# A change to a kernel

A Trainium2 kernel in Tile. Each change is traced through the code before it is run; then its result is given, and at the end why.

## The inputs

From the reference program:

~~~python
D_MODEL = 1024
BATCH = 1
SEQ = 1024
DEPTH = 2
HEAD_DIM = 64
N_HEADS = D_MODEL // HEAD_DIM
INNER = N_HEADS * HEAD_DIM
ROT_DIM = HEAD_DIM // 4
ROPE_THETA = 500000.0
DSWA_GROUPS = ((128, 1), (512, 4), (2048, 16))
N_GROUPS = len(DSWA_GROUPS)
BLOCK = 128
N_MIXERS = 2
EPS = 1e-6
FOX_IN = 4 * INNER + N_HEADS
DSW_IN = 3 * N_GROUPS * INNER + INNER
kernel_name = "fox_dilated_swa_gated_hybrid"
_drawn_inputs = setup_inputs
def setup_inputs(seed: int = 0) -> dict:
    key = jax.random.key(seed)
    ks = jax.random.split(key, 13)
    n_fox = (DEPTH + 1) // N_MIXERS
    n_dsw = DEPTH // N_MIXERS
    f32 = jnp.float32
    x = jax.random.normal(ks[0], (BATCH, SEQ, D_MODEL), f32)
    offset = jax.random.randint(ks[1], (BATCH, 1), 0, 4096, dtype=jnp.int32)
    positions = offset + jnp.arange(SEQ, dtype=jnp.int32)[None, :]
    norm_g = 1.0 + 0.02 * jax.random.normal(ks[2], (DEPTH, D_MODEL), f32)
    fox_w_in = jax.random.normal(ks[3], (n_fox, D_MODEL, FOX_IN), f32) * D_MODEL ** -0.5
    fox_b_f = jax.random.uniform(ks[4], (n_fox, N_HEADS), f32, minval=1.0, maxval=4.0)
    fox_q_norm = 1.0 + 0.02 * jax.random.normal(ks[5], (n_fox, HEAD_DIM), f32)
    fox_k_norm = 1.0 + 0.02 * jax.random.normal(ks[6], (n_fox, HEAD_DIM), f32)
    fox_w_out = jax.random.normal(ks[7], (n_fox, INNER, D_MODEL), f32) * (2 * INNER) ** -0.5
    dsw_w_in = jax.random.normal(ks[8], (n_dsw, D_MODEL, DSW_IN), f32) * D_MODEL ** -0.5
    dsw_q_norm = 1.0 + 0.02 * jax.random.normal(ks[9], (n_dsw, N_GROUPS, HEAD_DIM), f32)
    dsw_k_norm = 1.0 + 0.02 * jax.random.normal(ks[10], (n_dsw, N_GROUPS, HEAD_DIM), f32)
    dsw_w_out = jax.random.normal(ks[11], (n_dsw, INNER, D_MODEL), f32) * (2 * INNER) ** -0.5
    return {"x": x, "positions": positions, "norm_g": norm_g,
            "fox_w_in": fox_w_in, "fox_b_f": fox_b_f, "fox_q_norm": fox_q_norm,
            "fox_k_norm": fox_k_norm, "fox_w_out": fox_w_out,
            "dsw_w_in": dsw_w_in, "dsw_q_norm": dsw_q_norm, "dsw_k_norm": dsw_k_norm,
            "dsw_w_out": dsw_w_out}
def setup_inputs(seed=0):
    import zlib
    import numpy as np
    out = dict(_drawn_inputs(seed))
    spreads = {}
    factors = {'norm_g': 8.0, 'fox_q_norm': 8.0, 'fox_k_norm': 8.0, 'dsw_q_norm': 8.0, 'dsw_k_norm': 8.0}
    for name, (base, spread) in spreads.items():
        noise = np.random.default_rng([zlib.crc32(name.encode()), seed]).standard_normal(out[name].shape)
        drawn = base * np.exp(spread * noise) if base else spread * noise
        out[name] = __import__('jax').numpy.asarray(drawn.astype(out[name].dtype))
    for name, factor in factors.items():
        out[name] = (out[name] * factor).astype(out[name].dtype)
    return out
~~~

## The kernel

This version passes the check below.

~~~python
import heapq
from contextlib import ExitStack
import numpy as np
import concourse.bass as bass
import concourse.tile as tile
from concourse import mybir
from concourse.masks import make_identity
from concourse._compat import with_exitstack
F32 = mybir.dt.float32
F32R = mybir.dt.float32r
F16 = mybir.dt.float16
BF16 = mybir.dt.bfloat16
I32 = mybir.dt.int32
AF = mybir.ActivationFunctionType
ALU = mybir.AluOpType
AX = mybir.AxisListType
PSUM = bass.MemoryType.PSUM
DRAM = bass.MemoryType.DRAM
P = 128
D = 1024
S = 1024
KT = D // P
NT = S // P
NH = 16
HD = 64
NHP = NH // 2
ROT = HD // 4
NG = 3
EPS = 1e-6
THETA = 500000.0
NEG = -1.0e30
BIG = 3.0e38
CB = 2
PARTS = ((0, 384), (384, 256), (640, 384))
N2 = 2 * CB
def tile_rows(g, t):
    if g == 0:
        return slice(t * P, (t + 1) * P, 1)
    if g == 1:
        z, b = t // 2, t % 2
        return slice(z + 512 * b, z + 512 * b + 4 * 127 + 1, 4)
    return slice(t, t + 8 * 127 + 1, 8)
def tile_cols(g, t):
    if g < 2:
        return slice(t * P, (t + 1) * P, 1)
    a = 2 * P * (t % 4) + t // 4
    return slice(a, a + 2 * 127 + 1, 2)
class Flow:
    def __init__(self):
        self.now = self.seq = 0
        self.heap = []
    def at(self, slot, fn):
        heapq.heappush(self.heap, (slot, self.seq, fn))
        self.seq += 1
    def tick(self):
        self.now += 1
        while self.heap and self.heap[0][0] <= self.now:
            heapq.heappop(self.heap)[2]()
    def drain(self):
        while self.heap:
            self.tick()
@with_exitstack
def trunk(ctx, tc, ins, out, cfg):
    nc = tc.nc
    if cfg["pin"]:
        ctx.enter_context(tc.manual_schedule(engines={mybir.EngineType.PE}))
    x, pos = ins["x"], ins["pos"]
    norm_g, gains, b_f = ins["norm_g"], ins["gains"], ins["b_f"]
    w_fox, w_dsw = ins["w_fox"], ins["w_dsw"]
    w_fgate, w_fo, w_gate, w_do = ([ins[f"{n}{i}"] for i in range(3)] for n in ("w_fgate", "w_fo", "w_gate", "w_do"))
    def pool(name, bufs, space=None):
        if space is None:
            return ctx.enter_context(tc.tile_pool(name=name, bufs=bufs))
        return ctx.enter_context(tc.tile_pool(name=name, bufs=bufs, space=space))
    const = pool("const", 1)
    w_p = pool("w", 1)
    sb = pool("sb", 2)
    sm = pool("sm", 4)
    ps_pj = pool("ps_pj", 3, PSUM)
    ps_s = pool("ps_s", 3, PSUM)
    ps_o = pool("ps_o", 2, PSUM)
    dram = pool("dram", 1, DRAM)
    flow = Flow()
    layer = {}
    def next_layer(bufs):
        if layer:
            layer["cm"].__exit__(None, None, None)
        layer["bufs"] = bufs
        layer["cm"] = tc.tile_pool(name="layer", bufs=1)
        layer["pool"] = layer["cm"].__enter__()
    def lay(shape, dtype, name, tag):
        return layer["pool"].tile(shape, dtype, name=name, tag=tag, bufs=layer["bufs"][tag])
    next_layer(cfg["l1"])
    y_d = dram.tile([S, D], F32, name="y_d")
    x1_d = dram.tile([D, S], F32, name="x1_d")
    xn_d = dram.tile([D, S], F32, name="xn_d")
    ss_d = dram.tile([S], F32, name="ss_d")
    c_d = dram.tile([NH, S], F32, name="c_d")
    gs_d = dram.tile([S, D], F32, name="gs_d")
    og_d = dram.tile([2, NHP, S, 132], F32, name="og_d")
    ident = const.tile([P, P], F32, name="ident")
    make_identity(nc, ident)
    band = const.tile([P, 2 * P], F32, name="band")
    nc.gpsimd.memset(band, 0.0)
    nc.gpsimd.affine_select(band, band, [[-1, 2 * P]], ALU.is_ge, NEG, base=P, channel_multiplier=1)
    nc.gpsimd.affine_select(band, band, [[1, 2 * P]], ALU.is_ge, NEG, base=0, channel_multiplier=-1)
    tri = band[:, P:]
    ident_b = const.tile([P, P], BF16, name="ident_b")
    nc.vector.tensor_copy(ident_b, ident)
    tri_b = const.tile([P, P], BF16, name="tri_b")
    nc.vector.tensor_copy(tri_b, tri)
    xh = const.tile([P, KT, S], F32R, name="xh")
    xl = const.tile([P, KT, S], F32R, name="xl")
    gr = const.tile([P, 4, 2, HD], F32, name="gr")
    sg = const.tile([P, 4], F32, name="sg")
    isg = const.tile([P, 4], F32, name="isg")
    ek = const.tile([P, 4], F32, name="ek")
    iek = const.tile([P, 4], F32, name="iek")
    def pow2_floor(dst, src):
        nc.vector.tensor_single_scalar(dst.bitcast(I32), src.bitcast(I32), 0x7F800000, ALU.bitwise_and)
    def gain_tables():
        gb = lay([P, 4, 2, HD], F32, name="gb", tag="ga")
        nc.sync.dma_start(gb, gains.partition_broadcast(P))
        nc.vector.scalar_tensor_tensor(gr[:, :, 1], gb[:, :, 0], HD ** -0.5, gb[:, :, 1], ALU.mult, ALU.mult)
        nc.vector.memset(gr[:, :, 0], 1.0)
        nc.vector.tensor_reduce(ek, gb[:, :, 1, :ROT], AX.X, ALU.max, apply_absolute_value=True)
        pow2_floor(ek, ek)
        nc.vector.tensor_scalar(ek, ek, 2.0 ** -60, 2.0 ** 60, ALU.max, ALU.min)
        nc.vector.reciprocal(iek, ek)
        for g in range(1, 4):
            nc.vector.tensor_scalar(gr[:, g, 1, :ROT], gb[:, g, 0, :ROT], ek[:, g : g + 1], HD ** -0.5, ALU.mult, ALU.mult)
            nc.vector.tensor_scalar(gr[:, g, 0, :ROT], gb[:, g, 1, :ROT], iek[:, g : g + 1], None, ALU.mult)
        nc.vector.tensor_reduce(sg, gr[:, :, 1], AX.X, ALU.max, apply_absolute_value=True)
        pow2_floor(sg, sg)
        nc.vector.tensor_scalar(sg, sg, 2.0 ** -8, 2.0 ** 12, ALU.max, ALU.min)
        nc.vector.reciprocal(isg, sg)
        for g in range(4):
            nc.vector.tensor_scalar(gr[:, g, 1], gr[:, g, 1], isg[:, g : g + 1], None, ALU.mult)
            nc.vector.tensor_scalar(gr[:, g, 0], gr[:, g, 0], sg[:, g : g + 1], None, ALU.mult)
    cs = const.tile([P, 24, ROT], F32, name="cs")
    sn = const.tile([P, 24, ROT], F32, name="sn")
    def rotary_tables():
        half = ROT // 2
        pi = sm.tile([P, 24], I32, name="rt_pi", bufs=1)
        nc.sync.dma_start(pi, pos)
        pf = sm.tile([P, 24], F32, name="rt_pf", bufs=1)
        nc.vector.tensor_copy(pf, pi)
        rt = lay([P, 5, 24, half], F32, name="rt", tag="ph")
        ang, hi, rnd, acc, tmp = (rt[:, i] for i in range(5))
        lo = ang
        for j in range(half):
            f = float(np.float32(THETA) ** np.float32(-(2.0 * j) / ROT))
            nc.vector.tensor_scalar(ang[:, :, j], pf, f, None, ALU.mult)
        inv = 1.0 / (2.0 * np.pi)
        c1 = float(np.floor(inv * 2.0 ** 14) / 2.0 ** 14)
        c2 = float(np.floor((inv - c1) * 2.0 ** 26) / 2.0 ** 26)
        c3 = float(np.float32(inv - c1 - c2))
        nc.vector.tensor_copy(hi.bitcast(F32R), ang)
        nc.vector.tensor_sub(lo, ang, hi)
        mg = 1.5 * 2.0 ** 23
        def wrap(t):
            nc.vector.tensor_scalar(rnd, t, mg, None, ALU.add)
            nc.vector.tensor_scalar(rnd, rnd, -mg, None, ALU.add)
            nc.vector.tensor_sub(t, t, rnd)
        nc.vector.tensor_scalar(acc, lo, c2 + c3, None, ALU.mult)
        nc.vector.scalar_tensor_tensor(acc, hi, c3, acc, ALU.mult, ALU.add)
        for src, cc in ((lo, c1), (hi, c2), (hi, c1)):
            nc.vector.tensor_scalar(tmp, src, cc, None, ALU.mult)
            wrap(tmp)
            nc.vector.tensor_add(acc, acc, tmp)
        wrap(acc)
        tp = float(np.nextafter(np.float32(2.0 * np.pi), np.float32(0)))
        nc.scalar.activation(sn[:, :, half:], acc, AF.Sin, scale=tp)
        nc.scalar.activation(sn[:, :, :half], acc, AF.Sin, scale=-tp)
        nc.vector.tensor_scalar(acc, acc, 0.25, None, ALU.add)
        wrap(acc)
        nc.scalar.activation(cs[:, :, :half], acc, AF.Sin, scale=tp)
        nc.vector.tensor_copy(cs[:, :, half:], cs[:, :, :half])
        exp_tables()
    def exp_tables():
        tc.keep_in_program_order(nc.scalar.preload_act_table_set("natural_log_exp_and_others"))
    gmax = const.tile([P, 2], F32, name="gmax")
    gmax2 = const.tile([P, 2], F32, name="gmax2")
    ones_f = sb.tile([P, P], F32, name="ones_f", tag="n2k", bufs=cfg["nb"])
    nc.vector.memset(ones_f, 1.0)
    ones = const.tile([P, P], F32R, name="ones")
    nc.vector.tensor_copy(ones, ones_f)
    under = {}
    turned = set()
    class Weights:
        def __init__(self, src, n, vcols=None, layer=0):
            self.src, self.n, self.vcols, self.layer = src, n, vcols, layer
            self.raw, self.slabs, self.vs = {}, [], None
            if vcols is not None:
                self.vm = sm.tile([P, KT // 2], F32, name="vm", tag="vm")
                self.vm2 = sm.tile([P, KT // 2], F32R, name="vm2", tag="vm2")
        def load(self, i, tag=None):
            if tag is None:
                self.raw[i] = w_p.tile([P, 2, 384], F32, name="raw", tag="raw", bufs=2)
            else:
                self.raw[i] = lay([P, 2, 384], F32, name="raw", tag=tag)
            nc.sync.dma_start(self.raw[i][:, :, : self.n], self.src[:, 2 * i : 2 * i + 2, :])
        def bound(self, i):
            if self.vcols is None:
                return
            nc.vector.tensor_reduce(self.vm[:, i : i + 1], self.raw[i][:, :, self.vcols], AX.XY, ALU.max, apply_absolute_value=True)
            if i == KT // 2 - 1:
                nc.vector.tensor_mul(self.vm2, self.vm, self.vm)
        def scale(self):
            if self.vcols is None:
                return
            ws = under["ps"][:, 384 : 384 + KT // 2]
            nc.tensor.matmul(ws, ones, self.vm2, start=True, stop=True)
            v1 = sm.tile([P, 1], F32, name="v1", tag="v1")
            nc.vector.tensor_reduce(v1, ws, AX.X, ALU.add)
            nc.vector.tensor_scalar(v1, v1, gmax2[:, self.layer : self.layer + 1], None, ALU.mult)
            e = v1.bitcast(I32)
            nc.vector.tensor_scalar(e, e, 1, 0x7FC00000, ALU.logical_shift_right, ALU.bitwise_and)
            nc.vector.tensor_scalar(e, e, float(127 << 22), None, ALU.add)
            nc.vector.tensor_single_scalar(e, e, 0x7F800000, ALU.bitwise_and)
            nc.vector.tensor_scalar(e, e, float(125 << 23), float(154 << 23), ALU.max, ALU.min)
            self.vs = sm.tile([P, 1], F32, name="vs", tag="vs")
            nc.vector.tensor_scalar(self.vs.bitcast(I32), e, -1.0, float(267 << 23), ALU.mult, ALU.add)
        def split(self, k, own=False):
            raw, n = self.raw[k // 2], self.n
            if "w2" in layer["bufs"] and k >= KT - 2:
                w = lay([P, 2, 384], F32R, name="w2", tag="w2")
            else:
                w = w_p.tile([P, 2, 384], F32R, name="w", tag="w", bufs=cfg["wbufs"])
            nc.scalar.copy(w[:, 0, :n], raw[:, k % 2, :n])
            eng = nc.vector if own or (cfg["wl"][self.layer] >> k) & 1 else nc.gpsimd
            eng.tensor_sub(w[:, 1, :n], raw[:, k % 2, :n], w[:, 0, :n].bitcast(F32))
            self.slabs.append(w)
        def ahead(self):
            s0 = flow.now
            for i in range(KT // 2):
                flow.at(s0 + cfg["wload"][i], lambda i=i: self.load(i))
                flow.at(s0 + cfg["wbound"][i], lambda i=i: self.bound(i))
            flow.at(s0 + cfg["wscale"], self.scale)
            for k in range(KT):
                flow.at(s0 + cfg["wsplit"][k], lambda k=k: self.split(k))
            return self
    def part(src, i, layer=0):
        return Weights(src[i], src[i].shape[2], None, layer)
    def project(w, cols):
        n = w.n
        ps = under["ps"] = ps_pj.tile([P, 512], F32, name="pj", tag="pj")
        for k in range(KT):
            for i, (a, j) in enumerate(((xh, 0), (xh, 1), (xl, 0))):
                nc.tensor.matmul(ps[:, :n], a[:, k, cols], w.slabs[k][:, j, :n], start=(k == 0 and i == 0), stop=(k == KT - 1 and i == 2))
            if k % 2:
                flow.tick()
        return ps
    def project_t(h, w, done):
        n = w.n // P
        todo = []
        for b in range(2):
            ms = [[m] for m in range(n)] if h else [list(range(n))]
            for mm in ms:
                for ks in [range(KT)] if h else [range(4), range(4, KT - 1), range(KT - 1, KT)]:
                    todo.extend((b, m, k) for m in mm for k in ks)
        s0 = flow.now
        ps = {}
        for i, (b, m, k) in enumerate(todo):
            if h == 0:
                assert all((t, (k > 3) + (k > 6)) in turned for t in range(4 * b, 4 * b + 4)), (b, k, turned)
            if k == 0:
                ps[m] = ps_pj.tile([P, 512], F32, name="pj", tag="pj")
            for x, (j, a) in enumerate(((0, xh), (0, xl), (1, xh))):
                nc.tensor.matmul(ps[m], w.slabs[k][:, j, m * P : (m + 1) * P], a[:, k, 512 * b : 512 * (b + 1)], start=(k == 0 and x == 0), stop=(k == KT - 1 and x == 2))
            if k == KT - 1:
                done(b, PARTS[h][0] // P + m, ps[m])
            while (flow.now - s0) * len(todo) < 4 * NT * (i + 1):
                flow.tick()
    def transpose_rows(row, k0, n, t):
        pt = ps_s.tile([P, 512], F32, name="pt", tag="s")
        for j in range(n):
            nc.tensor.transpose(pt[:, j * P : (j + 1) * P], row[:, j * P : (j + 1) * P], ident)
        pv = pt[:, : n * P].rearrange("p (k s) -> p k s", k=n)
        dh = xh[:, k0 : k0 + n, t * P : (t + 1) * P]
        with tc.high_priority(cfg["ph_"]):
            nc.scalar.copy(dh, pv)
            nc.vector.tensor_sub(xl[:, k0 : k0 + n, t * P : (t + 1) * P], pv, dh.bitcast(F32))
    def inv_sqrt(y, v, n, a):
        nc.scalar.activation(y, v, AF.Ln)
        nc.scalar.activation(y, y, AF.Exp, scale=-0.5)
        nc.vector.tensor_mul(a, y, y)
        nc.vector.scalar_tensor_tensor(a, a, -0.5, v, ALU.mult, ALU.mult)
        nc.vector.scalar_tensor_tensor(y, a, 1.5, y, ALU.add, ALU.mult)
    def load_gbc(layer):
        gbc = lay([P, D], F32, name="gbc", tag="ph")
        nc.sync.dma_start(gbc, norm_g[layer].partition_broadcast(P))
        gm = gmax[:, layer : layer + 1]
        nc.vector.tensor_reduce(gm, gbc, AX.X, ALU.max, apply_absolute_value=True)
        nc.vector.tensor_mul(gmax2[:, layer : layer + 1], gm, gm)
        nc.vector.tensor_scalar(gmax2[:, layer : layer + 1], gmax2[:, layer : layer + 1], 2.0 * D, None, ALU.mult)
    def heads_begin():
        u = sb.tile([P, 2, 4, HD], F32, name="u", tag="u", bufs=cfg["ub"])
        sq = sb.tile([P, 2, 4 * HD], F32, name="sq", tag="sq", bufs=cfg["qb"])
        return u, sq, {}
    def heads_tile(ps, gi, t, hd, vt, vs, eps):
        u, sq = hd[:2]
        nc.vector.tensor_mul(
            u[:, t % 2].rearrange("p (a b) d -> p a b d", a=2),
            ps[:, : 4 * HD].rearrange("p (a b d) -> p a b d", a=2, b=2),
            gr[:, gi].unsqueeze(2).broadcast_to([P, 2, 2, HD]),
        )
        nc.scalar.activation(sq[:, t % 2], ps[:, : 4 * HD], AF.Square)
        if t % 2:
            with tc.high_priority(cfg["ph_"]):
                heads_sums(ps, eps, hd)
        pv = ps[:, 256:384].rearrange("p (e d) -> p e d", e=2)
        nc.scalar.activation(vt[:, t, :, HD : 2 * HD], pv, AF.Copy, scale=vs)
        nc.vector.scalar_tensor_tensor(vt[:, t, :, :HD], pv, vs, vt[:, t, :, HD : 2 * HD], ALU.mult, ALU.subtract)
    def heads_sums(ps, eps, hd):
        sq, w = hd[1:]
        w["ss"], w["a"], w["y"] = (ps[:, 384 + 8 * i : 392 + 8 * i].rearrange("p (i b) -> p i b", i=2) for i in range(3))
        nc.vector.tensor_reduce(w["ss"], sq.rearrange("p i (b d) -> p i b d", d=HD), AX.X, ALU.add)
        v = w["v"] = sm.tile([P, 2, 4], F32, name="rs_v", tag="rs_v4")
        nc.vector.scalar_tensor_tensor(v, w["ss"], 1.0 / HD, eps.unsqueeze(2).broadcast_to([P, 2, 4]), ALU.mult, ALU.add)
    def heads_pair(gi, t, hd):
        u, sq, w = hd
        if gi > 0:
            half = ROT // 2
            ti = (gi - 1) * NT + t
            c = cs[:, ti : ti + 2].unsqueeze(2)
            s = sn[:, ti : ti + 2].unsqueeze(2)
            ra = sm.tile([P, 2, 4, ROT], F32, name="ra", tag="ra", bufs=2)
            rb = sm.tile([P, 2, 4, ROT], F32, name="rb", tag="rb", bufs=2)
            nc.gpsimd.tensor_mul(ra, u[:, :, :, :ROT], c.broadcast_to([P, 2, 4, ROT]))
            nc.gpsimd.tensor_mul(rb[:, :, :, :half], u[:, :, :, half:ROT], s[:, :, :, :half].broadcast_to([P, 2, 4, half]))
            nc.gpsimd.tensor_mul(rb[:, :, :, half:], u[:, :, :, :half], s[:, :, :, half:].broadcast_to([P, 2, 4, half]))
            nc.gpsimd.tensor_add(u[:, :, :, :ROT], ra, rb)
        v, a, y = w["v"], w["a"], w["y"]
        r = sm.tile([P, 2, 4], F32, name="rs_y", tag="rs_y4")
        nc.scalar.activation(r, v, AF.Ln)
        nc.scalar.activation(r, r, AF.Exp, scale=-0.5)
        nc.scalar.activation(a, r, AF.Square)
        nc.vector.scalar_tensor_tensor(a, a, -0.5, v, ALU.mult, ALU.mult)
        nc.vector.scalar_tensor_tensor(y, a, 1.5, r, ALU.add, ALU.mult)
        hl = sb.tile([P, 2, 6, 2, HD], F16, name="hl", tag="hl", bufs=cfg["hb"])
        nc.vector.tensor_mul(u, u, y.unsqueeze(3).broadcast_to([P, 2, 4, HD]))
        nc.scalar.copy(hl[:, :, :4, 0], u)
        nc.gpsimd.tensor_sub(hl[:, :, :4, 1], u, hl[:, :, :4, 0])
        nc.vector.tensor_copy(hl[:, :, 4:], hl[:, :, 2:4, ::-1])
        def turn():
            qk_t = lay([P, 12, P], F16, name="qk_t", tag="qk_t")
            nc.sync.dma_start_transpose(qk_t, hl.rearrange("p i a b d -> p (i a b d)"))
            return qk_t.rearrange("p (i a) s -> p i a s", i=2)
        return turn
    def key_runs(look):
        runs = []
        for j in look:
            if runs and j % 2 and runs[-1][0] == j - 1:
                runs[-1][1] = 2
            else:
                runs.append([j, 1])
        return runs
    def scores(s, qk, i, e, keys, more):
        c0 = 0
        for kk, j, cnt in keys:
            for h, blk in enumerate((2 + e, 4 + e)):
                nc.tensor.matmul(
                    s[:, c0 : c0 + cnt * P].rearrange("p (c s) -> p c s", c=cnt),
                    qk[:, i, blk],
                    kk[:, j : j + cnt, e],
                    start=(h == 0),
                    stop=(h == 1 and not more),
                    skip_group_check=True,
                )
            c0 += cnt * P
    def v_tile(vs):
        vt = lay([P, NT, 2, 129], F16, name="vt", tag="vt")
        nc.scalar.activation(vt[:, :, :, 128], vs.unsqueeze(2).broadcast_to([P, NT, 2]), AF.Copy)
        return vt
    def gates(src, w, nxt, rows, before=None, after=None):
        for h, (c0, n) in enumerate(PARTS):
            w2 = part(src, h + 1).ahead() if h < 2 else nxt().ahead()
            for t in range(NT):
                if h == 0 and before is not None:
                    before(t)
                pg = project(w, tile_cols(0, t))
                if w.n > n:
                    after(t, pg[:, n : w.n])
                ps = pg[:, :n]
                e = sb.tile([P, n], F32, name="ge", tag="n2k", bufs=cfg["nb"])
                nc.vector.tensor_scalar(e, ps, rows[:, 1, t : t + 1], 44.0, ALU.mult, ALU.min)
                nc.scalar.activation(e, e, AF.Exp)
                nc.scalar.activation(e, e, AF.Ln, bias=1.0)
                nc.scalar.activation(e, e, AF.Exp, scale=-1.0)
                nc.vector.scalar_tensor_tensor(e, e, rows[:, 0, t : t + 1], ps, ALU.mult, ALU.mult)
                nc.sync.dma_start(gs_d[t * P : (t + 1) * P, c0 : c0 + n], e)
            w = w2
        return w
    def p_transpose(ne, nk, exps, splits):
        ph = lay([P, ne, 2, nk], F16, name="ph", tag="ph")
        pt = lay([P, ne * 2 * nk // P, P], F16, name="ptt", tag="ptt")
        for p, acc in exps:
            nc.scalar.activation(p, p, AF.Exp, bias=acc, scale=-1.0)
        for e, cols, p, pool_l in splits:
            if cfg["ph"]:
                nc.scalar.copy(ph[:, e, 0, cols], p)
            else:
                nc.vector.tensor_copy(ph[:, e, 0, cols], p)
            (nc.gpsimd if pool_l else nc.vector).tensor_sub(ph[:, e, 1, cols], p, ph[:, e, 0, cols])
        nc.sync.dma_start_transpose(pt, ph.rearrange("p e a k -> p (e a k)"))
        return pt.rearrange("p (e a k) s -> p e a k s", a=2, e=ne)
    def pv(o, e, blocks, vt):
        n = len(blocks)
        for b, (hi, lo, j) in enumerate(blocks):
            nc.tensor.matmul(o[:, e, :], hi, vt[:, j, e, HD:], start=(b == 0), stop=False, skip_group_check=True)
            nc.tensor.matmul(o[:, e, :HD], hi, vt[:, j, e, :HD], start=False, stop=False, skip_group_check=True)
            nc.tensor.matmul(o[:, e, :], lo, vt[:, j, e, HD:], start=False, stop=(b == n - 1), skip_group_check=True)
    exp_tables()
    gt = const.tile([P, KT], F32, name="gt")
    rx = const.tile([P, 3, NT], F32, name="rx")
    xts = {}
    def load_xt(t, h):
        xts[t, h] = lay([P, 512], F32, name=f"xt{h}", tag="ga")
        nc.sync.dma_start(xts[t, h].rearrange("p (k s) -> p k s", k=4), ins["xt"][t, :, 4 * h : 4 * h + 4, :])
    def split_xt(t, h):
        xv = xts.pop((t, h)).rearrange("p (k s) -> p k s", k=4)
        pool = t > 1 and h
        (nc.gpsimd if pool else nc.vector).tensor_mul(xv, xv, gt[:, 4 * h : 4 * h + 4].unsqueeze(2).broadcast_to([P, 4, P]))
        dh = xh[:, 4 * h : 4 * h + 4, t * P : (t + 1) * P]
        if pool:
            nc.gpsimd.tensor_copy(dh, xv)
        else:
            nc.scalar.copy(dh, xv)
        nc.vector.tensor_sub(xl[:, 4 * h : 4 * h + 4, t * P : (t + 1) * P], xv, dh.bitcast(F32))
    xrs = {}
    def load_row(t):
        xrs[t] = lay([P, D], F32, name="xrow", tag="ptt")
        nc.sync.dma_start(xrs[t], x[t * P : (t + 1) * P, :])
    def row_factor(t):
        xr = xrs.pop(t)
        v = sm.tile([P, 3], F32, name="nv", tag="nv")
        nc.scalar.activation(xr, xr, AF.Square, accum_out=v[:, 1:2])
        nc.vector.tensor_scalar(v[:, 0:1], v[:, 1:2], 1.0 / D, EPS, ALU.mult, ALU.add)
        nc.vector.tensor_scalar(rx[:, 2, t : t + 1], v[:, 0:1], EPS, None, ALU.mult)
        inv_sqrt(rx[:, 0, t : t + 1], v[:, 0:1], 1, v[:, 2:3])
        nc.vector.tensor_scalar(rx[:, 1, t : t + 1], rx[:, 0, t : t + 1], -1.0, None, ALU.mult)
    w = part(w_fgate, 0)
    load_xt(0, 0)
    nc.sync.dma_start(gt, ins["norm_gt"])
    w.load(0)
    w.load(1)
    load_xt(0, 1)
    for i in range(2, KT // 2):
        w.load(i, "ph")
    for h in range(2):
        load_xt(1, h)
    for t in range(2):
        load_row(t)
    split_xt(0, 0)
    for k in range(KT):
        if k == 3:
            split_xt(0, 1)
        w.split(k, True)
    for h in range(2):
        split_xt(1, h)
    row_factor(0)
    def x_ready(t):
        if t + 2 < NT:
            for h in range(2):
                load_xt(t + 2, h)
            load_row(t + 2)
            for h in range(2):
                split_xt(t + 2, h)
        if t + 1 < NT:
            row_factor(t + 1)
        if t == 0:
            flow.at(36, lambda: load_gbc(0))
            flow.at(40, gain_tables)
    bfb = const.tile([P, NH], F32, name="bfb")
    nc.sync.dma_start(bfb, b_f.partition_broadcast(P))
    zt = lay([P, NT, NH], F32, name="zt", tag="p")
    def forget_logits(t, ps):
        nc.vector.scalar_tensor_tensor(zt[:, t], ps, rx[:, 0, t : t + 1], bfb, ALU.mult, ALU.add)
        if t < NT - 1:
            return
        a = lay([P, NT, NH], F32, name="fa", tag="p")
        nc.vector.scalar_tensor_tensor(a, zt, -1.0, zt, ALU.mult, ALU.max)
        nc.scalar.activation(a, a, AF.Exp, scale=-1.0)
        nc.scalar.activation(a, a, AF.Ln, bias=1.0)
        nc.vector.tensor_scalar(zt, zt, -1.0, 0.0, ALU.mult, ALU.max)
        nc.vector.tensor_add(zt, zt, a)
        flow.at(flow.now + 6, forget_sums)
    def forget_sums():
        one = sb.tile([NH, 512], F32, name="one", tag="n2k", bufs=cfg["nb"])
        nc.vector.memset(one, 1.0)
        c = lay([NH, S], F32, name="fc", tag="ph")
        for h in range(2):
            pz = ps_s.tile([P, 512], F32, name="pz", tag="s")
            for j in range(4):
                nc.tensor.transpose(pz[:NH, j * P : (j + 1) * P], zt[:, 4 * h + j], ident)
            nc.vector.tensor_tensor_scan(c[:, h * 512 : (h + 1) * 512], one, pz[:NH], c[:, 511:512] if h else 0.0, ALU.mult, ALU.add)
        nc.sync.dma_start(c_d, c)
    def urgent(fn, key, slot):
        def go():
            if cfg[key]:
                with tc.high_priority(cfg[key]):
                    fn()
            else:
                fn()
        flow.at(slot, go)
    bcs = {}
    def load_bc(hp, h, es=(0, 1)):
        for e in es:
            bcs[hp, e, h] = lay([P, 512], F32, name="bc", tag="ga")
            nc.sync.dma_start(bcs[hp, e, h], c_d[2 * hp + e, h * 512 : (h + 1) * 512].partition_broadcast(P))
    def fox_tile(hp, t, kts, vt, sl):
        LP = cfg["lpf"]
        nk = (t + 1) * P
        st = {}
        pieces = [(a, min(a + 512, nk)) for a in range(0, nk, 512)]
        both = len(pieces) == 1
        accs = {}
        ptl = {}
        ps = {0: [], 1: []}
        def score(e, c):
            a, b = pieces[c]
            if e == 0 and c == 0:
                gs = st["gs"] = lay([P, P], F32, name="gsf", tag="gsl")
                nc.sync.dma_start(gs, gs_d[t * P : (t + 1) * P, hp * P : (hp + 1) * P])
            if c == 0:
                accs[e] = BIG
                st["acc"] = sm.tile([P, 2], F32, name="acc", tag="acc", bufs=8)
            if t < 2:
                if e == 0:
                    st["p"] = lay([P, 2, nk], F32, name="p", tag="p")
                p = st["p"][:, e]
            else:
                p = lay([P, b - a], F32, name="p", tag="p")
            ps[e].append(p)
            s = ps_s.tile([P, 512], F32, name="s", tag="s")
            runs = [(kts[j // 2], j % 2, n) for j, n in key_runs(range(a // P, b // P))]
            scores(s, kts[t // 2], t % 2, e, runs, b < nk)
            if b == nk:
                nc.tensor.matmul(s[:, t * P - a : b - a], ident_b, tri_b, start=False, stop=True, skip_group_check=True)
            acc = st["acc"][:, c : c + 1]
            nc.vector.tensor_tensor_reduce(p, s[:, : b - a], bcs[hp, e, a // 512][:, : b - a], -1.0, accs[e], ALU.add, ALU.min, acc)
            accs[e] = acc
            pl = (cfg["pl"] & 1, cfg["pl"] >> 1 & 1)
            if c < len(pieces) - 1 or both and e == 0:
                return
            if both:
                exps = [(ps[i][0], accs[i]) for i in range(2)]
                if t < 2:
                    splits = [(slice(0, 2), slice(0, nk), st["p"], pl[1])]
                else:
                    splits = [(i, slice(0, nk), ps[i][0], pl[i]) for i in range(2)]
                pt = p_transpose(2, nk, exps, splits)
                for i in range(2):
                    ptl[i] = [(pt[:, i, 0, j], pt[:, i, 1, j], j) for j in range(t + 1)]
            else:
                exps = [(p, accs[e]) for p in ps[e]]
                splits = [(0, slice(*pieces[i]), ps[e][i], pl[i]) for i in range(2)]
                pt = p_transpose(1, nk, exps, splits)
                ptl[e] = [(pt[:, 0, 0, j], pt[:, 0, 1, j], j) for j in range(t + 1)]
        def values(e):
            if e == 0:
                st["o"] = ps_o.tile([P, 2, HD + 1], F32, name="o", tag="o")
            pv(st["o"], e, ptl[e], vt)
            if e == 1:
                finish()
        def finish():
            o = st["o"]
            rec = sm.tile([P, 2], F32, name="rec", tag="rec")
            nc.vector.reciprocal(rec, o[:, :, HD])
            y = sb.tile([P, P], F32, name="y", tag="y")
            for e in range(2):
                nc.vector.scalar_tensor_tensor(y[:, e * HD : (e + 1) * HD], o[:, e, :HD], rec[:, e : e + 1], st["gs"][:, e * HD : (e + 1) * HD], ALU.mult, ALU.mult)
            if hp == NHP - 1:
                turn_last(y, t, flow.now + 3)
            else:
                nc.sync.dma_start(y_d[t * P : (t + 1) * P, hp * P : (hp + 1) * P], y)
        ts, tv = cfg["fox"][both]
        for e in range(2):
            for c in range(len(pieces)):
                urgent(lambda e=e, c=c: score(e, c), "ps", sl + ts[e * len(pieces) + c])
            urgent(lambda e=e: values(e), "pv", sl + LP + tv[e])
    def turn_y(t, g, slots):
        for h, (n, (s0, s1)) in enumerate(zip((4, 3), slots)):
            def load(h=h, n=n, s1=s1):
                yt = lay([P, 512], F32, name="yt", tag="ga")
                nc.sync.dma_start(yt[:, : n * P], y_d[tile_rows(g, t), 512 * h : 512 * h + n * P])
                def go():
                    transpose_rows(yt, 4 * h, n, t)
                    turned.add((t, h))
                flow.at(s1, go)
            flow.at(s0, load)
    def turn_last(y, t, s):
        def go():
            transpose_rows(y, KT - 1, 1, t)
            turned.add((t, 2))
        flow.at(s, go)
    def fox_weights(hp):
        return Weights(w_fox[hp], 384, slice(256, 384), 0)
    w = gates(w_fgate, w, lambda: fox_weights(0), rx, x_ready, forget_logits)
    for hp in range(NHP):
        w2 = (fox_weights(hp + 1) if hp + 1 < NHP else part(w_fo, 0)).ahead()
        s0 = flow.now
        if hp == 0:
            load_bc(0, 0)
        for h, e, slot in cfg["bc"]:
            if hp + 1 - h < NHP:
                flow.at(s0 + slot, lambda n=hp + 1 - h, h=h, e=e: load_bc(n, h, (e,)))
        kts = []
        vt = v_tile(w.vs)
        vsr = sm.tile([P, NT], F32, name="vsr", tag="vsr")
        nc.scalar.activation(vsr, rx[:, 0], AF.Copy, scale=w.vs)
        for t in range(NT):
            ps = project(w, tile_cols(0, t))
            if t % 2 == 0:
                hd = heads_begin()
            heads_tile(ps, 0, t, hd, vt, vsr[:, t : t + 1], rx[:, 2, t - 1 : t + 1])
            if t % 2:
                with tc.high_priority(cfg["ph_"]):
                    turn = heads_pair(0, t - 1, hd)
                    flow.at(flow.now + (6 if hp < NHP - 1 else 4), lambda turn=turn, kts=kts: kts.append(turn()))
                for i in range(2):
                    tt = t - 1 + i
                    fox_tile(hp, tt, kts, vt, s0 + (cfg["due"][tt] if hp < NHP - 1 else 4 * tt + 18))
            if hp == NHP - 1:
                a = max(flow.now + 1, s0 + cfg["due"][t] - 4 * NT + cfg["lpf"] + 9)
                turn_y(t, 0, [(flow.now + 1, flow.now + 8), (a, a + 7)])
        w = w2
    gt2 = const.tile([P, KT], F32, name="gt2")
    nc.sync.dma_start(gt2, ins["norm_gt2"])
    rx2 = const.tile([P, 3, 3 * NT], F32, name="rx2")
    acc = lay([P, 2, 512], F32, name="sacc", tag="vt")
    def halves(d, m, b):
        return d.rearrange("(m p) (z b s) -> m b p z s", p=P, z=4, b=2)[m, b]
    def grown(b, m, ps):
        xr = sb.tile([P, 512], F32, name="xr", tag="n2k", bufs=cfg["nb"])
        nc.sync.dma_start(xr, ins["xp"][m, b])
        xv = xr.rearrange("p (z s) -> p z s", z=4)
        nc.vector.tensor_add(xv, ps.rearrange("p (s z) -> p z s", z=4), xv)
        nc.sync.dma_start(halves(x1_d, m, b), xv)
        xg = lay([P, 512], F32, name="xg", tag="p")
        nc.scalar.activation(xg, xr, AF.Copy, scale=gt2[:, m : m + 1])
        nc.sync.dma_start(halves(xn_d, m, b), xg.rearrange("p (z s) -> p z s", z=4))
        if m == 0:
            nc.scalar.activation(acc[:, b], xr, AF.Square)
        else:
            sq = lay([P, 512], F32, name="nsq", tag="p")
            nc.scalar.activation(sq, xr, AF.Square)
            flow.at(flow.now + 3, lambda: nc.gpsimd.tensor_add(acc[:, b], acc[:, b], sq))
    def sums(b):
        so = ps_o.tile([P, 512], F32, name="so", tag="o")
        nc.tensor.matmul(so[:1], ones[:, :1].bitcast(F32), acc[:, b], start=True, stop=True)
        row = lay([P, 512], F32, name="ssrow", tag="p")
        nc.scalar.copy(row[:1].rearrange("o (s z) -> o z s", z=4), so[:1].rearrange("o (z s) -> o z s", z=4))
        nc.sync.dma_start(ss_d.rearrange("(b o s) -> b o s", b=2, o=1)[b], row[:1])
        ssq = lay([P, 3 * NT], F32, name="ssq", tag="gsl")
        g0 = ss_d.rearrange("(b t p) -> b p t", b=2, p=P)[b]
        nc.sync.dma_start(ssq[:, 4 * b : 4 * b + 4], g0)
        if b == 0:
            return factors(ssq, 0, 4)
        for z in range(4):
            nc.sync.dma_start(ssq[:, 8 + 2 * z : 10 + 2 * z], ss_d.rearrange("(b p z) -> z p b", b=2, z=4)[z])
        nc.sync.dma_start(ssq[:, 16:], ss_d.rearrange("(p t) -> p t", t=NT))
        factors(ssq, 4, 3 * NT)
    def factors(ssq, c0, c1):
        c = slice(c0, c1)
        v = lay([P, 2, 3 * NT], F32, name="sv", tag="gsl")
        nc.vector.tensor_scalar(v[:, 0, c], ssq[:, c], 1.0 / D, EPS, ALU.mult, ALU.add)
        nc.vector.tensor_scalar(rx2[:, 2, c], v[:, 0, c], EPS, None, ALU.mult)
        inv_sqrt(rx2[:, 0, c], v[:, 0, c], 1, v[:, 1, c])
        nc.vector.tensor_scalar(rx2[:, 1, c], rx2[:, 0, c], -1.0, None, ALU.mult)
    def take(b, m):
        xs = lay([P, 2, 512], F32, name="xs", tag="ptt")
        for i in range(2):
            nc.sync.dma_start(xs[:, i].rearrange("p (z s) -> p z s", z=4), halves(xn_d, m + i, b))
        def split(i):
            xv = xs[:, i].rearrange("p (z s) -> p z s", z=4)
            dh, dl = (a[:, m + i, 512 * b : 512 * (b + 1)].rearrange("p (s z) -> p z s", z=4) for a in (xh, xl))
            nc.scalar.copy(dh, xv)
            nc.vector.tensor_sub(dl, xv, dh.bitcast(F32))
        return split
    for h in range(len(PARTS)):
        w2 = (part(w_fo, h + 1) if h < 2 else part(w_gate, 0)).ahead()
        s0 = flow.now
        if h == 1:
            load_gbc(1)
            rotary_tables()
        if h == 2:
            for b, (loads, t0, d) in enumerate((((12, 13, 14, 18), 17, 3), ((26, 28, 30, 34), 33, 2))):
                for m in range(0, KT, 2):
                    def get(b=b, m=m, s1=s0 + t0 + m * d // 2):
                        split = take(b, m)
                        for i in range(2):
                            flow.at(s1 + i, lambda i=i: split(i))
                    flow.at(s0 + loads[m // 2], get)
                flow.at(s0 + 16 * (b + 1) + 10, lambda b=b: sums(b))
        project_t(h, w, grown)
        w = w2
    turned.clear()
    order = [(hp, 0) for hp in range(NHP)] + [(hp, g) for hp in range(NHP) for g in (2, 1)]
    def dsw_weights(ci):
        hp, g = order[ci]
        return Weights(w_dsw[g, hp], 384, slice(256, 384), 1)
    def switch(t):
        if t == NT - 1:
            next_layer(cfg["l2"])
            odd_keys()
    masks = {}
    def odd_keys():
        par_i = lay([P, P], I32, name="par_i", tag="gsl")
        nc.gpsimd.iota(par_i, [[1, P]], base=P, channel_multiplier=-1)
        nc.vector.tensor_single_scalar(par_i, par_i, 1, ALU.bitwise_and)
        par = lay([P, P], F32, name="par", tag="par")
        nc.vector.tensor_scalar(par, par_i, NEG, None, ALU.mult)
        nc.gpsimd.affine_select(par, par, [[-1, P]], ALU.is_ge, NEG, base=0, channel_multiplier=1)
        masks[2] = par
    w = gates(w_gate, w, lambda: dsw_weights(0), rx2, switch)
    written = set()
    def dsw_pair(g, t0, qks, vt, done, get, LSD, LPD):
        mask = masks.get(g)
        look, at = [], [0]
        for i in range(2):
            b = ((t0 + i), i, 0)[g]
            look.append([t0 + i - 1, t0 + i] if b > 0 else [t0 + i])
            at.append(at[i] + 2 * len(look[i]) * P)
        n = at[2]
        st = {}
        def score():
            st["p"] = lay([P, n], F32, name="p", tag="p")
            st["dst"] = get()
            ss = [ps_s.tile([P, 512], F32, name="s2", tag="s") for e in range(2)]
            for i in range(2):
                js = range(t0 + i + 1 - len(look[i]), t0 + i + 1)
                keys = [(qks[1 + j // 2 - t0 // 2], j % 2, c) for j, c in key_runs(js)]
                for e in range(2):
                    scores(ss[i][:, 2 * e * P :], qks[1], i, e, keys, False)
            for i in range(2):
                acc = st["dst"][:, i, :, 65]
                nb = len(look[i])
                nk = nb * P
                p = st["p"][:, at[i] : at[i + 1]].rearrange("p (e k) -> p e k", e=2)
                m = mask if mask is not None else (band if nb > 1 else tri)
                for e in range(2):
                    nc.vector.tensor_tensor_reduce(p[:, e], ss[i][:, 2 * e * P : 2 * e * P + nk], m, -1.0, BIG, ALU.add, ALU.min, acc[:, e : e + 1])
                    nc.scalar.activation(p[:, e], p[:, e], AF.Exp, bias=acc[:, e : e + 1], scale=-1.0)
            ph = lay([P, 2, n], F16, name="ph", tag="ph")
            pt = st["pt"] = lay([P, 2, n // P, P], F16, name="ptt", tag="ptt")
            nc.scalar.copy(ph[:, 0], st["p"])
            nc.gpsimd.tensor_sub(ph[:, 1], st["p"], ph[:, 0])
            nc.sync.dma_start_transpose(pt.rearrange("p a k s -> p (a k) s"), ph.rearrange("p a k -> p (a k)"))
        def values():
            pt, dst = st["pt"], st["dst"]
            ob = ps_o.tile([P, 512], F32, name="ob", tag="o")
            o = ob[:, : N2 * (HD + 1)].rearrange("p (i e d) -> p i e d", i=2, e=2)
            for i in range(2):
                nb = len(look[i])
                for e in range(2):
                    k = at[i] // P + e * nb
                    pv(o[:, i], e, [(pt[:, 0, k + x], pt[:, 1, k + x], j) for x, j in enumerate(look[i])], vt)
            done(dst, ob)
        urgent(score, "ps", flow.now + LSD)
        urgent(values, "pv", flow.now + LSD + LPD)
    def weigh(cmb):
        av = cmb[0].rearrange("p g t e d -> p g (t e) d")
        nm = av[:, :, :, 65]
        mm = sm.tile([P, N2], F32, name="mm", tag="mm")
        nc.vector.tensor_reduce(mm, nm.rearrange("p g n -> p n g"), AX.X, ALU.min)
        wt = cmb[2] = sm.tile([P, 3, N2], F32, name="wt", tag="wt")
        nc.gpsimd.tensor_sub(wt, mm.unsqueeze(1).broadcast_to([P, 3, N2]), nm)
        nc.scalar.activation(wt, wt, AF.Exp)
        ag = av[:, 1:, :, : HD + 1]
        nc.gpsimd.tensor_mul(ag, ag, wt[:, 1:].unsqueeze(3).broadcast_to([P, 2, N2, HD + 1]))
        nc.gpsimd.tensor_add(ag[:, 0], ag[:, 0], ag[:, 1])
    def combine(hp, t, cmb, ob):
        gv = cmb[1].rearrange("p t (e d) -> p (t e) d", e=2)
        o = ob[:, : N2 * (HD + 1)].rearrange("p (n d) -> p n d", n=N2)
        nc.vector.tensor_mul(o, o, cmb[2][:, 0].unsqueeze(2).broadcast_to([P, N2, HD + 1]))
        nc.vector.tensor_add(o, o, cmb[0][:, 1, :, :, : HD + 1].rearrange("p t e d -> p (t e) d"))
        den = sm.tile([P, N2], F32, name="den", tag="den")
        nc.vector.reciprocal(den, o[:, :, HD])
        y = o[:, :, :HD]
        nc.vector.tensor_mul(y, y, den.unsqueeze(2).broadcast_to([P, N2, HD]))
        t0 = t - CB + 1
        y2 = lay([P, N2, HD], F32, name="y2", tag="gsl")
        nc.vector.tensor_mul(y2, y, gv)
        if hp == NHP - 1:
            for i in range(CB):
                turn_last(y2.rearrange("p (t e) d -> p t (e d)", e=2)[:, i], t0 + i, flow.now + 3 + i)
        else:
            nc.sync.dma_start(
                pair_rows(y_d[:, hp * P : (hp + 1) * P], t),
                y2.rearrange("p (t e) d -> p t (e d)", e=2),
            )
    def pair_rows(v, t):
        return v.rearrange("(b p z) d -> z p b d", b=CB, p=P)[t // CB]
    def load_cmb(hp, t, cmb):
        assert all((hp, g, i) in written for g, i in [(0, i) for i in range(NT)] + [(2, t // 2), (2, t // 2 + 4)])
        cmb[1] = lay([P, CB, P], F32, name="gsd", tag="gsl")
        for gg in range(2):
            nc.sync.dma_start(
                cmb[0][:, 1 + gg].rearrange("p t e d -> p t (e d)"),
                pair_rows(og_d[gg, hp], t),
            )
        nc.sync.dma_start(cmb[1], pair_rows(gs_d[:, hp * P : (hp + 1) * P], t))
    def reload_x(t):
        for h in range(2):
            xt = lay([P, 4, P], F32, name="x2", tag="ga")
            nc.sync.dma_start(xt, xn_d.rearrange("(h k p) c -> h p k c", k=4, p=P)[h, :, :, t * P : (t + 1) * P])
            def split(h=h, xt=xt):
                dh = xh[:, 4 * h : 4 * h + 4, t * P : (t + 1) * P]
                nc.scalar.copy(dh, xt)
                nc.vector.tensor_sub(xl[:, 4 * h : 4 * h + 4, t * P : (t + 1) * P], xt, dh.bitcast(F32))
            flow.at(flow.now + 5 + h, split)
    for ci, (hp, g) in enumerate(order):
        w2 = (dsw_weights(ci + 1) if ci + 1 < len(order) else part(w_do, 0)).ahead()
        vt = v_tile(w.vs)
        vsr = sm.tile([P, NT], F32, name="vsr", tag="vsr")
        nc.scalar.activation(vsr, rx2[:, 0, g * NT : (g + 1) * NT], AF.Copy, scale=w.vs)
        qks = [None]
        for t in range(NT):
            if ci == NHP - 1:
                reload_x(t)
            ps = project(w, tile_cols(g, t))
            LSD, LPD = cfg["lsd"][max(0, ci - len(order) + 3)]
            if t % 2 == 0:
                hd = heads_begin()
            f = g * NT + t
            heads_tile(ps, g + 1, t, hd, vt, vsr[:, t : t + 1], rx2[:, 2, f - 1 : f + 1])
            if t % 2 == 0:
                continue
            t0 = t - 1
            with tc.high_priority(cfg["ph_"]):
                qks = [qks[-1], heads_pair(g + 1, t0, hd)()]
            if g != 1:
                def done(og, ob, g=g, hp=hp, t0=t0):
                    nc.scalar.copy(og[:, :, :, : HD + 1], ob[:, : N2 * (HD + 1)].rearrange("p (i e d) -> p i e d", i=2, e=2))
                    rows = og_d[g // 2, hp].rearrange("(i p) d -> i p d" if g == 0 else "(p i) d -> i p d", p=P)
                    nc.sync.dma_start(rows[t0 : t0 + 2].rearrange("i p d -> p i d"), og.rearrange("p i e d -> p i (e d)"))
                    written.update(((hp, g, t0), (hp, g, t0 + 1)))
                dsw_pair(g, t0, qks, vt, done, lambda: lay([P, 2, 2, 66], F32, name="og", tag="og"), LSD, LPD)
            else:
                cmb = {}
                def get(cmb=cmb):
                    cmb[0] = lay([P, 3, CB, 2, 66], F32, name="cmb", tag="cmb")
                    return cmb[0][:, 0]
                def done(dst, ob, hp=hp, t=t, cmb=cmb):
                    if hp == NHP - 1:
                        combine(hp, t, cmb, ob)
                    else:
                        flow.at(flow.now + 1, lambda: combine(hp, t, cmb, ob))
                dsw_pair(g, t0, qks, vt, done, get, LSD, LPD)
                flow.at(flow.now + LSD + 2, lambda hp=hp, t0=t0, cmb=cmb: load_cmb(hp, t0, cmb))
                flow.at(flow.now + LSD + LPD - 5, lambda cmb=cmb: weigh(cmb))
                if hp == NHP - 1:
                    for i in range(2):
                        turn_y(t0 + i, 1, [(flow.now + a + 2 * i, flow.now + b + 2 * i) for a, b in cfg["ty2"]])
        w = w2
    def finished(b, m, ps):
        xr = sb.tile([P, 512], F32, name="xr", tag="n2k", bufs=cfg["nb"])
        c = slice(512 * b, 512 * (b + 1))
        nc.sync.dma_start(xr, x1_d[m * P : (m + 1) * P, c])
        nc.vector.tensor_add(xr, ps, xr)
        nc.sync.dma_start(out[m * P : (m + 1) * P, c], xr)
    for h in range(len(PARTS)):
        w2 = part(w_do, h + 1).ahead() if h < 2 else None
        project_t(h, w, finished)
        w = w2
    flow.drain()
    layer["cm"].__exit__(None, None, None)
CFG = dict(pin=1, bc=((1, 0, 26), (1, 1, 28), (0, 0, 38), (0, 1, 46)), wl=(0x50, 0x50), ps=0, pv=100, ph_=100, ph=1, wbufs=12, pl=3, um=3, lpf=8, lsd=((16, 16), (16, 14), (14, 11)), ty2=((0, 4), (1, 5)), hb=1, ub=2, qb=1, nb=3, fox=(((0, 0, 2, 2), (2, 4)), ((0, 0), (4, 4))), due=(29, 33, 39, 45, 35, 41, 49, 57), l1=dict(ga=7, ptt=3, ph=2, p=4, qk_t=6, vt=3, gsl=3), l2=dict(ga=4, cmb=3, ptt=3, ph=2, p=2, qk_t=3, og=3, vt=3, gsl=3, par=1), wload=(0, 4, 13, 20), wbound=(9, 14, 22, 27), wscale=28, wsplit=(10, 11, 15, 16, 29, 29, 30, 30))
def host_layout(inputs):
    a = {k: np.asarray(v) for k, v in inputs.items()}
    c = np.ascontiguousarray
    wi = a["fox_w_in"][0]
    wd = a["dsw_w_in"][0]
    def parts(w):
        w = w.reshape(KT, P, D).transpose(1, 0, 2)
        return [c(w[:, :, c0 : c0 + n]) for c0, n in PARTS]
    r = {}
    r["x"] = c(a["x"][0])
    ps = a["positions"][0]
    cols = [ps[tile_rows(g, t)] for g in range(3) for t in range(NT)]
    r["xt"] = c(r["x"].reshape(NT, P, KT, P).transpose(0, 3, 2, 1))
    r["xp"] = c(r["x"].reshape(2, P, 4, KT, P).transpose(3, 0, 4, 2, 1).reshape(KT, 2, P, 512))
    for i, nm in enumerate(("norm_gt", "norm_gt2")):
        r[nm] = c(a["norm_g"][i].reshape(KT, P).T)
    r["pos"] = c(np.stack(cols, axis=1))
    r["norm_g"] = c(a["norm_g"])
    gl = [a["fox_q_norm"][0], a["fox_k_norm"][0]]
    for g in range(3):
        gl += [a["dsw_q_norm"][0, g], a["dsw_k_norm"][0, g]]
    r["gains"] = c(np.stack(gl).reshape(4, 2, HD))
    r["b_f"] = c(a["fox_b_f"][0])
    r["w_fox"] = c(wi[:, : 3 * D].reshape(KT, P, 3, NHP, P)[:, :, (1, 0, 2)].transpose(3, 1, 0, 2, 4).reshape(NHP, P, KT, 384))
    for nm, w in (("w_fgate", wi[:, 3 * D : 4 * D]), ("w_fo", a["fox_w_out"][0]), ("w_gate", wd[:, 9 * D :]), ("w_do", a["dsw_w_out"][0])):
        for i, w_i in enumerate(parts(w)):
            r[f"{nm}{i}"] = w_i
    r["w_fgate1"] = c(np.concatenate([r["w_fgate1"], wi[:, 4 * D :].reshape(KT, P, NH).transpose(1, 0, 2)], axis=2))
    r["w_dsw"] = c(wd[:, : 9 * D].reshape(KT, P, 3, 3, NHP, P)[:, :, (1, 0, 2)].transpose(3, 4, 1, 0, 2, 5).reshape(3, NHP, P, KT, 384))
    return r
def kernel(**inputs):
    import concourse.bacc as _bacc
    from concourse.bass_utils import run_bass_kernel_spmd as _run
    arrays = host_layout(inputs)
    nc = _bacc.Bacc("TRN2", target_bir_lowering=False, num_devices=1)
    ins, feed = {}, {}
    for name, arr in arrays.items():
        feed[f"in_{name}"] = arr
        ins[name] = nc.dram_tensor(f"in_{name}", arr.shape, mybir.dt.from_np(arr.dtype), kind="ExternalInput").ap()
    out = nc.dram_tensor("out_0", (D, S), F32, kind="ExternalOutput").ap()
    with tile.TileContext(nc, schedule_with_timeline_sim=True) as tc:
        trunk(tc, ins, out, CFG)
    r = _run(nc, [feed], core_ids=[0])
    return np.ascontiguousarray(r.results[0]["out_0"].reshape(D, 4, 2, P).transpose(2, 3, 1, 0)).reshape(1, S, D)
~~~

## The check

Each version is built for the chip and then run in the instruction-level simulator with its race detector on. The run must end, and the outputs must be finite and agree with the reference within bounds. A version can fail by a data race, a semaphore race, a deadlock, NaN or inf, wrong values, a read of memory that it has not written, or a refusal by the build. The simulator fills memory that was never written with NaN and refuses most reads of bytes that still belong to an earlier tile. Tile gives a tile its slot at its first write; tiles of one tag take their slots in the order in which the code first writes them, while other ready work may be reordered; a deadlock over slots is found when the kernel is built. The race detector takes semaphore waits and drains, with what follows from them, as order. Queue order serves between TensorE's matmuls and transposes, except in the row-tile case below; on another engine it does not order a compute instruction's write after an earlier compute instruction's read, whatever the distance. It also counts as data races, when nothing orders them, two engines on one PSUM bank and 32-partition quadrant, reads included; two matmuls from different row tiles of one tiling mode into one bank and quadrant; and two Pool instructions in which different Q7 cores both read or both write the same 16 partitions, the cores being counted from each operand's start partition. A wait on an engine's compute instruction covers its earlier compute instructions. Most reads of SBUF or PSUM bytes last written under another tensor's name are refused, padding included.

## Change 1, to the kernel above

~~~diff
--- before.py
+++ after.py
@@ -195,6 +195,8 @@
                 self.vm = sm.tile([P, KT // 2], F32, name="vm", tag="vm")
                 self.vm2 = sm.tile([P, KT // 2], F32R, name="vm2", tag="vm2")
         def load(self, i, tag=None):
+            if i == 0 and tag is None and "raw0" in layer["bufs"]:
+                tag = "raw0"
             if tag is None:
                 self.raw[i] = w_p.tile([P, 2, 384], F32, name="raw", tag="raw", bufs=2)
             else:
@@ -867,7 +869,7 @@
         w = w2
     flow.drain()
     layer["cm"].__exit__(None, None, None)
-CFG = dict(pin=1, bc=((1, 0, 26), (1, 1, 28), (0, 0, 38), (0, 1, 46)), wl=(0x50, 0x50), ps=0, pv=100, ph_=100, ph=1, wbufs=12, pl=3, um=3, lpf=8, lsd=((16, 16), (16, 14), (14, 11)), ty2=((0, 4), (1, 5)), hb=1, ub=2, qb=1, nb=3, fox=(((0, 0, 2, 2), (2, 4)), ((0, 0), (4, 4))), due=(29, 33, 39, 45, 35, 41, 49, 57), l1=dict(ga=7, ptt=3, ph=2, p=4, qk_t=6, vt=3, gsl=3), l2=dict(ga=4, cmb=3, ptt=3, ph=2, p=2, qk_t=3, og=3, vt=3, gsl=3, par=1), wload=(0, 4, 13, 20), wbound=(9, 14, 22, 27), wscale=28, wsplit=(10, 11, 15, 16, 29, 29, 30, 30))
+CFG = dict(pin=1, bc=((1, 0, 26), (1, 1, 28), (0, 0, 38), (0, 1, 46)), wl=(0x50, 0x50), ps=0, pv=100, ph_=100, ph=1, wbufs=12, pl=3, um=3, lpf=8, lsd=((16, 16), (16, 14), (14, 11)), ty2=((0, 4), (1, 5)), hb=1, ub=2, qb=1, nb=3, fox=(((0, 0, 2, 2), (2, 4)), ((0, 0), (4, 4))), due=(29, 33, 39, 45, 35, 41, 49, 57), l1=dict(ga=7, ptt=3, ph=2, p=4, qk_t=6, vt=3, gsl=3), l2=dict(ga=3, cmb=3, ptt=3, ph=2, p=2, qk_t=3, og=3, vt=3, gsl=2, par=1, raw0=1), wload=(0, 4, 13, 20), wbound=(9, 14, 22, 27), wscale=28, wsplit=(10, 11, 15, 16, 29, 29, 30, 30))
 def host_layout(inputs):
     a = {k: np.asarray(v) for k, v in inputs.items()}
     c = np.ascontiguousarray
~~~

### Trace

1. Hunks.
- Hunk 1, `Weights.load`: chunk 0 of a weight set goes to the layer pool under tag `raw0` when the current layer lists it, instead of `w_p` tag `raw` (bufs=2). Shape stays [P,2,384] F32.
- Hunk 2, `CFG` `l2`: `ga` 4→3, `gsl` 3→2, new `raw0=1`. `l1` is unchanged.

2. Space. `raw0` adds 2·384·4 = 3072 B per partition. One `ga` slot (`x2` [P,4,P], `yt` [P,512]) frees 2048 B. One `gsl` slot (`gsd` [P,2,128], `y2` [P,4,64], 1024 B each; `par_i` 512 B) frees 1024 B. The net is 0.

3. `raw0` lifetime. `switch(7)` opens l2 at slot 28 of gates part 0. `part(src,1).ahead()` ran its `load(0)` at s0+0 or s0+1, under l1, so it used `raw`. From `part(w_gate,2)` on, chunk 0 uses `raw0`. Its readers are `bound(0)` at s0+9 and `split(0)`, `split(1)` at s0+10 and s0+11. The next `load(0)` comes at s0+32, after those readers in program order. The last reader precedes the closing `layer["cm"].__exit__`. `load` writes `[:, :, : self.n]` and `split` reads `[:, k % 2, :n]`, so the 256-wide parts read no unwritten columns. Tag `raw` now holds chunks 1 to 3: load(1) at 4, load(2) at 13, load(3) at 20. load(3) needs chunk 1 freed, and splits 2 and 3 run at 15 and 16. This is looser than before.

4. `ga`=3 in `reload_x` (ci=7). Two `x2` tiles are written at s0+4t and split at +5 and +6. Trip 0 takes A0 and A1. Trip 1, at slot 4, puts B0 in the third slot, and B1 must wait for A0's split at slot 5. That split is `nc.scalar.copy(dh, xt)` and an `nc.vector.tensor_sub` into `xh` and `xl` columns of tile 0, so apart from its own load it waits on `project(t=0)`, the PE reads of slots 0 to 4. That project does not need B1. Only PE is pinned (`engines={mybir.EngineType.PE}`), so the DMA queue can run other ready work meanwhile. The result is a delay, and the splits contain no PE instruction that could close a cycle.

5. `ga`=3 in `turn_y` (g=1, hp=7). With `ty2=((0,4),(1,5))` and N the slot of the pair:
- i=0: load at N with transpose at N+4, load at N+1 with transpose at N+5.
- i=1: load at N+2 with transpose at N+6, load at N+3 with transpose at N+7.

The fourth load needs the first tile freed by the PE transpose at N+4. Its own reader is at N+7, later in pinned PE order. The next pair starts at N+8, and its first load reuses tile 2's slot, freed at N+5. Every wait points backward in PE order.

6. `gsl`=2, middle trips. For g=1 and hp<7, ci ≤ 21 gives `lsd[0]` = (16,16), because max(0, ci−21)=0. Pairs come 8 slots apart within a part, at N = s0+8, +16, +24, +32.
- `load_cmb` at N+18 writes `gsd`.
- `values` runs at N+32, and `combine` at N+33 writes `y2`.

For s0=0, `gsd` tiles G0 to G3 are written at 26, 34, 42, 50, and `y2` tiles Y0 to Y3 at 41, 49, 57, 65. The tag's write order is G0, G1, Y0, G2, Y1, G3, Y2, Y3.

7. Does Y0 get a slot? G0 and G1 come first in the tag's write order and hold both slots. G0's only reader is `nc.vector.tensor_mul(y2, y, gv)`, with `gv = cmb[1].rearrange(...)`, and that same instruction is Y0's first write. G0 is released only after it, so Y0 needs G1's slot. G1's only reader is the multiply that writes Y1, and Y1 follows Y0 and G2 in the tag's write order. So Y0 waits on G1's release, G1's release waits on Y1's write, and Y1's write waits on Y0. With three slots, G0, G1 and Y0 coexisted. G2 then took G0's slot and Y1 took Y0's slot after its store DMA, which is why the old value worked.

8. Is the slot count exact? `load_cmb` for pair 1 is at 16+18=34 and `combine` for pair 0 at 8+32+1=41, so G1 precedes Y0 by 7 slots. The first g=1 part is ci=9, (hp 0, g 1). `par_i` is freed early by `odd_keys` and changes nothing.

9. Other places. The diff adds no new engine instruction, PSUM bank or dtype. The DMA into `raw0` is a plain F32 copy.

10. Weighing. `raw0` and `ga`=3 close in steps 3 to 5, and space is neutral. The `gsl`=2 cycle in step 7 follows from the tag's write order on every schedule and would be found when the kernel is built. The forecast is a deadlock over `gsl` slots at the first `combine` of ci=9.

Verdict before the run: it deadlocks (chance of passing: 5 in 100).

### Result

The version deadlocked.

~~~text
DeadlockException: Deadlock detected!
Tile xr_25176 (needed by I-25177, InstDMACopy from kernel.py::863) is waiting for a slot of tag 'n2k' of pool 'sb' (bufs=3); all of that tag's slots are held by xr_24990, xr_25000, xr_25014.
Tile w_16946 (needed by I-16947, InstTensorCopy from kernel.py::232) is waiting for a slot of tag 'w' (without tag= or offset=, a tile's tag is its name) of pool 'w' (bufs=12); all of that tag's slots are held by w_16026, w_16035, w_16072, w_16121, w_16329, w_16332, w_16341, w_16344, w_16598, w_16614, w_16651, w_16704.
Tile raw_17612 (needed by I-17613, InstDMACopy from kernel.py::204) is waiting for a slot of tag 'raw0' of pool 'layer' (bufs=1); all of that tag's slots are held by raw_17059.
Tile y2_16585 (needed by I-16586, InstTensorTensor from kernel.py::787) is waiting for a slot of tag 'gsl' of pool 'layer' (bufs=2); all of that tag's slots are held by gsd_16288, gsd_16446.
Tile raw_17087 (needed by I-17088, InstDMACopy from kernel.py::204) is waiting for a slot of tag 'raw' (without tag= or offset=, a tile's tag is its name) of pool 'w' (bufs=2); all of that tag's slots are held by raw_16636, raw_16777.
Tile ob_16811 (needed by I-16812, InstMatmult from kernel.py::413) is waiting for a slot of tag 'o' of pool 'ps_o' (bufs=2); all of that tag's slots are held by ob_16502, ob_16660.
If the tiles on a line above must be live at the same time, raise bufs= for their tag or give some of them another tag.
  line 913, in kernel: with tile.TileContext(nc, schedule_with_timeline_sim=True) as tc:
~~~

## Trying a fix

Step 7 found it: `y2_16585` waits for a `gsl` slot, and bufs=2 are held by `gsd_16288` and `gsd_16446`. `gsd_16288` cannot retire before the multiply that first writes `y2_16585`. A repair can remove that overlap; writing the product in place keeps `gsl=2` and the space balance.

~~~diff
--- before.py
+++ after.py
@@ -784,5 +784,5 @@
         nc.vector.tensor_mul(y, y, den.unsqueeze(2).broadcast_to([P, N2, HD]))
         t0 = t - CB + 1
-        y2 = lay([P, N2, HD], F32, name="y2", tag="gsl")
+        y2 = gv
         nc.vector.tensor_mul(y2, y, gv)
         if hp == NHP - 1:
~~~

`combine` no longer needs a second slot. The gate tile lives from N+18 to its store at N+33, and the tile two pairs later is loaded at N+34, so two slots suffice. For hp=7 the life is N+16 to the transposes at N+28 and N+29, before N+32. The multiply overlaps its input exactly, and both views have equal layout. Space is unchanged. The remaining risk is a deadlock over `ga` or `raw0` that the first one hid. Chance of passing: 88 in 100.

The patched version passed the check.

The pass confirms that writing the product over the gate tile removes the overlap. The patched version was not run on a chip. This is a cure that keeps the whole change. It gives up an overlap: the next gate load into a slot waits for the store of the product, or for its transposes at hp=7, where before it waited only for the multiply.

## Why change 1 failed

The deciding rule is Tile's, as the check states it: a tile gets its slot at its first write, and the tiles of one tag are first written in code order. An instruction that reads one tile and first writes another of the same tag needs both slots at once, besides the slots of tiles of the tag written before it whose last use cannot run before it. The third slot protected these lines before the change.

On a chip. The build stops while the instructions are being ordered, so no program exists and nothing reaches a chip.

The trace in hindsight. The forecast of the trace was right, and step 7 decided it, with the write order from step 6. That the blocked tile belongs to ci=9 is likely, but the message does not name the part.

The passing run of the patched version supports steps 3 to 5 as well: `raw0=1` and `ga=3` stand in it unchanged. It also bears out that the other waits in the message, those on `o`, `w`, `raw`, `raw0` and `n2k`, followed from the blocked `gsl` tile, since no slot count was changed. The space balance of step 2 holds, because the patch adds no slot.

To carry over. When lowering `bufs` for a tag, lay out the first writes of that tag's tiles in code order. Where one instruction reads a tile of the tag and first writes another, count that pair plus every other tile of the tag written before it whose last use cannot run before it. A last use that stands later in the code but waits for nothing blocked can still free its slot, as in steps 4 and 5. If the input is dead after that instruction and the layouts are equal, writing in place removes the second tile.
